# A change to a kernel

A Trainium2 kernel in raw Bass. Each change is traced through the code before it is run; then its result is given, and at the end why.

## The inputs

From the reference program:

~~~python
D_MODEL = 1024
BATCH = 1
SEQ = 256
DEPTH = 2
N_MIXERS = 2
N_A_LAYERS = (DEPTH + 1) // 2
N_B_LAYERS = DEPTH // 2
RMS_EPS = 1e-6
NEG_INF = -1e30
A_GROUPS = ((128, 1), (512, 4), (2048, 16))
A_N_GROUPS = len(A_GROUPS)
A_HEADS = 16
A_HEAD_DIM = D_MODEL // A_HEADS
A_WIDTH = A_HEADS * A_HEAD_DIM
A_IN_WIDTH = A_N_GROUPS * 3 * A_WIDTH
ROPE_THETA = 10000.0
B_HEADS = 4
B_KEY_DIM = D_MODEL // 2 // B_HEADS
B_VAL_DIM = D_MODEL // B_HEADS
B_QK_WIDTH = B_HEADS * B_KEY_DIM
B_V_WIDTH = B_HEADS * B_VAL_DIM
B_GATE_RANK = 16
B_GATE_TAU = 16.0
B_CHUNK = 64
B_IN_WIDTH = 2 * B_QK_WIDTH + 2 * B_V_WIDTH + 2 * B_GATE_RANK
FFN_HIDDEN = -(-8 * D_MODEL // (3 * 256)) * 256
DEPTH_2 = 1
CTX_LEN = 256
GRID_W = 64
ATTN_HEADS = 8
ATTN_KV_HEADS = 2
ATTN_GROUP = ATTN_HEADS // ATTN_KV_HEADS
HEAD_DIM = 128
ROPE_AXIS_DIM = HEAD_DIM // 2
Q_BLOCK = 128
GDN_HEADS = 8
GDN_DK = 128
GDN_DV = 128
GDN_CHUNK = 64
SHORT_CONV = 3
D_FF = 2816
FFN_CONV = 3
NORM_EPS = 1e-6
def setup_inputs(seed=0):
    out = dict(first_inputs(seed))
    for name, value in second_inputs(seed + 1).items():
        if name != "x":
            out[name + "_2"] = value
    return out
def setup_inputs(seed=0):
    import zlib
    import numpy as np
    out = dict(_drawn_inputs(seed))
    spreads = {}
    factors = {'a_q_norm': 8.0,
     'a_k_norm': 8.0,
     'b_gate_bias_f': 3.76,
     'b_gate_bias_b': 3.673,
     'b_out_norm': 15.504,
     'ctx_2': 19.087,
     'c_ctx_2': 10.196,
     'b_mod_2': 4.142,
     'q_norm_w_2': 200.0,
     'k_norm_w_2': 200.0,
     'a_log_2': 3.342,
     'gdn_norm_w_2': 41.039,
     'ffn_conv_b_2': 34.761}
    for name, (base, spread) in spreads.items():
        noise = np.random.default_rng([zlib.crc32(name.encode()), seed]).standard_normal(out[name].shape)
        drawn = base * np.exp(spread * noise) if base else spread * noise
        out[name] = jnp.asarray(drawn.astype(out[name].dtype))
    for name, factor in factors.items():
        out[name] = (out[name] * factor).astype(out[name].dtype)
    return out
~~~

## The kernel

This version passes the check below. Parts that the changes do not touch are left out, as marked.

~~~python
from contextlib import contextmanager
import concourse.bass as bass
from concourse import mybir
import numpy as np
F32 = mybir.dt.float32
F32R = mybir.dt.float32r
I32 = mybir.dt.int32
ALU = mybir.AluOpType
ACT = mybir.ActivationFunctionType
AX = mybir.AxisListType
P = 128
D = 1024
KT = D // P
SEQ = 256
TT = SEQ // P
EPS = 1e-6
CW = 512
HK = 4
# ... lines 19 to 31 left out
GDN_HEADS, GDN_D = 8, 128
NT2 = 4
LEVELS = (2, 4, 8, 16, 32, 64)
# ... lines 35 to 37 left out
def constants():
# ... lines 39 to 41 left out
    c["ident"] = np.eye(P, dtype=f32)
# ... lines 43 to 52 left out
    tok = by_class().reshape(TT, P).T.astype(f32)
# ... lines 54 to 58 left out
    tok = np.arange(SEQ).reshape(TT, P).T.astype(f32)
# ... lines 60 to 84 left out
        self.sem, self.by, self.n, self.counts = nc.alloc_semaphore("s_" + name), by, 0, newest
    def inc(self, ins):
        ins.then_inc(self.sem, 1)
        self.n += 1
        if self.counts:
            Signal.newest[self.by] = (self.sem, self.n)
# ... lines 91 to 93 left out
def bc(ap, axis, n):
# ... lines 95 to 97 left out
    return ap.to_broadcast(shape)
NRAW, NHI = 4, 3
class Weights:
# ... lines 101 to 130 left out
    def lo(self, h):
# ... lines 132 to 134 left out
        self.lo_ok.inc(dve.tensor_tensor(self.wlo[:, h % NRAW, 0:nk, :], self.raw[:, h % NRAW, 0:nk, :],
                                         self.whi[:, h % NHI, 0:nk, :].bitcast(F32), ALU.subtract))
# ... lines 137 to 156 left out
def build(nc, ins, out, const_at, vec_at, row_at):
    pe, act, dve, pool, sp = nc.tensor, nc.scalar, nc.vector, nc.gpsimd, nc.sync
    Signal.newest.clear()
    ts, as_, vs, gs = (Signal(nc, n, n + "_steps") for n in ("pe", "act", "dve", "pool"))
# ... lines 161 to 171 left out
    ps = nc.alloc_psum_tensor("ps", [P, 8, 512], F32)
# ... lines 173 to 219 left out
    ident = const("ident")
    W = Weights(nc, raw, whi, wlo)
    class Stage:
        def __init__(self):
            self.upto = [Signal.newest[e] for e in ("pe", "act", "dve", "pool") if e in Signal.newest]
        def meet(self, eng):
            for sem, n in self.upto:
                eng.wait_ge(sem, n)
    def xh(k, t0, t1, seq=0):
        return xs[:, 2 * seq, k, t0:t1]
    def xl(k, t0, t1, seq=0):
        return xs[:, 2 * seq + 1, k, t0:t1]
# ... lines 232 to 235 left out
    def keep_warm(bank, n):
        for _ in range(n):
            pe.matmul(ps[:, bank, :], ident, cst[:, 0:CW], start=True, stop=True)
# ... lines 239 to 244 left out
    def chunk_tok(chunk, banks, tiles=(0, 1), parts=(0, 1), keep=False):
        for s in parts:
# ... lines 247 to 250 left out
            for b, t in zip(banks, tiles):
                for k in range(HK):
                    kk, t0 = s * HK + k, (t % 2) * P
                    i_ = mm3(ps[:, b, :], xh(kk, t0, t0 + P, t // 2), xl(kk, t0, t0 + P, t // 2),
# ... lines 255 to 287 left out
    class Split:
# ... lines 289 to 304 left out
        def on_pe(self, groups=range(KT // 2)):
            for g in groups:
                for j in range(2):
                    for t in range(TT):
                        i_ = pe.transpose(ps[:, self.banks[g], (j * 2 + t) * P:(j * 2 + t + 1) * P], self.src(t, 2 * g + j), ident)
                xs_tr.inc(i_)
        def tile_on_pe(self, t):
            for k in range(KT):
# ... lines 313 to 317 left out
                i_ = pe.transpose(to, self.src(t, k), ident)
                if t and k % 2:
                    xs_tr.inc(i_)
        def on_act(self, groups=range(KT // 2)):
            for g in groups:
                hs = self.half(0, g)
                if self.shift is not None:
                    act.wait_ge(xs_mod.sem, self.mod0 + g + 1)
                    i_ = act.activation(hs, self.staged(g), ACT.Copy)
                else:
                    act.wait_ge(xs_tr.sem, self.tr0 + g + 1)
                    if self.scale is None and self.perm is None:
                        i_ = act.activation(hs, self.view(g), ACT.Copy)
                    else:
                        for k in range(2):
                            by = 1.0 if self.scale is None else self.scale[:, 2 * g + k:2 * g + k + 1]
                            i_ = act.activation(self.put(hs[:, k]), self.seen(self.view(g)[:, k]), ACT.Copy, scale=by)
                xs_hi.inc(i_)
        def on_dve(self, groups=range(KT // 2)):
# ... lines 337 to 344 left out
            for g in groups:
                hs, ls = self.half(0, g), self.half(1, g)
                dve.wait_ge(xs_hi.sem, self.hi0 + g + 1)
                if self.shift is not None:
                    i_ = dve.tensor_tensor(ls, self.staged(g), hs.bitcast(F32), ALU.subtract)
                elif self.scale is None and self.perm is None:
                    i_ = dve.tensor_tensor(ls, self.view(g), hs.bitcast(F32), ALU.subtract)
                else:
                    for k in range(2):
                        if self.scale is None:
                            i_ = dve.tensor_tensor(self.put(ls[:, k]), self.seen(self.view(g)[:, k]), self.put(hs[:, k].bitcast(F32)),
                                                   ALU.subtract)
                        else:
                            i_ = dve.scalar_tensor_tensor(self.put(ls[:, k]), self.seen(self.view(g)[:, k]), self.scale[:, 2 * g + k:2 * g + k + 1],
                                                          self.put(hs[:, k].bitcast(F32)), ALU.mult, ALU.subtract)
# ... lines 360 to 362 left out
    def first_norm(scale, chunk):
# ... lines 364 to 393 left out
        def on_pe():
            pe.wait_ge(first_in.sem, first_in.n)
            for _ in range(8):
                pe.matmul(ps[:, 0, 0:P], ident, ident, start=True, stop=True)
# ... lines 398 to 400 left out
            for _ in range(16):
                pe.matmul(ps[:, 0, 0:P], ident, ident, start=True, stop=True)
# ... lines 403 to 405 left out
    def last_tok(chunk, banks, seq):
        for t, b in enumerate(banks):
            for s, half in enumerate(chunk):
# ... lines 409 to 411 left out
                for k in range(HK):
                    kk, t0 = s * HK + k, t * P
                    i_ = mm3(ps[:, b, :], xh(kk, t0, t0 + P, seq), xl(kk, t0, t0 + P, seq), wh[:, k, :], wl[:, k, :], kk == 0, kk == KT - 1)
# ... lines 415 to 423 left out
    class Norm:
# ... lines 425 to 442 left out
        def split(self, last, ahead=None):
# ... lines 444 to 447 left out
            for t in range(TT):
                pe.wait_ge(st_ready.sem, self.ready[t])
                parts.tile_on_pe(t)
                if ahead is None:
                    keep_warm((self.bank + 4) % 8, (2, 2 if self.shift is None else 4)[t])
# ... lines 453 to 504 left out
    def narrow(srcs, raw_, halves, bank, n, m=32):
# ... lines 506 to 513 left out
        def on_dve():
            dve.wait_ge(nw_raw.sem, n_in)
            dve.wait_ge(nw_hi.sem, lo_at)
            nw_lo.inc(dve.tensor_tensor(halves[:, 1], raw_, halves[:, 0].bitcast(F32), ALU.subtract))
# ... lines 518 to 532 left out
    def ffn(up, down, nxt, norm, conv=None, gate=None, beside=None, at_=None, ahead=None, mod=None):
# ... lines 534 to 538 left out
        at_ = at_ or Stage()
# ... lines 540 to 584 left out
        def on_act():
            at_.meet(act)
# ... lines 587 to 616 left out
        def on_dve():
            at_.meet(dve)
            for ci in range(N_FFC):
# ... lines 620 to 648 left out
                ff_lo.inc(dve.tensor_tensor(hid[:, 1, ci * 2:ci * 2 + 2, :], val[:, par, :, :],
                                            hid[:, 0, ci * 2:ci * 2 + 2, :].bitcast(F32), ALU.subtract))
# ... lines 651 to 694 left out
    class Modulation:
        def __init__(self, chunks, slots, lat, ctx):
            self.chunks, self.at_, self.slots = chunks, Stage(), slots
# ... lines 698 to 709 left out
        def load(self):
            self.at_.meet(pool)
# ... lines 712 to 835 left out
    N_CH, N_U, N_P = 9, 2 * A_HEADS, A_HEADS // 2
    def layer_a(chunks, out_chunks, nxt, norm):
# ... lines 838 to 856 left out
        at_, rows_at, gs0 = Stage(), rows_in.n + 16, gs.n
# ... lines 858 to 881 left out
        def on_pe():
            at_.meet(pe)
# ... lines 884 to 887 left out
            def piece(j, t, s):
# ... lines 889 to 893 left out
                elif s == 0:
# ... lines 895 to 901 left out
            def transposed(p, i):
                if i:
                    pe.wait_ge(aa_q.sem, 2 * p + i)
                elif p:
                    pe.wait_ge(aa_k.sem, p)
                if p == 4 and i == 0:
                    keep_warm(4, 2)
                if p % 4 == 0:
                    pe.wait_ge(hr_out.sem, 6 if p == 0 else 12)
                for j in range(4):
                    n = 4 * i + j
                    i_ = pe.transpose(ps[:, 4, j * P:(j + 1) * P], q_k[:, n // 6, n % 6 // 2, n % 2, p * P:(p + 1) * P], ident)
# ... lines 914 to 929 left out
            def transposes(u):
# ... lines 931 to 933 left out
                for j in range(4):
                    i_ = pe.transpose(ps[:, 2, j * P:(j + 1) * P], E[:, u % 2, j * P:(j + 1) * P], ident)
# ... lines 936 to 951 left out
            for u in range(N_U):
                p, first = u // 4, u < N_U // 2
# ... lines 954 to 958 left out
                if first:
# ... lines 960 to 964 left out
                if first:
# ... lines 966 to 984 left out
        def on_act():
            at_.meet(act)
# ... lines 987 to 1021 left out
            for u in range(N_U):
# ... lines 1023 to 1036 left out
                first = u < N_U // 2
                if first:
# ... lines 1039 to 1047 left out
        def on_dve():
            at_.meet(dve)
# ... lines 1050 to 1115 left out
        def on_pool():
            at_.meet(pool)
# ... lines 1118 to 1138 left out
    lb_ln, lb_ex, lb_evac, lb_kt = (Signal(nc, "act", "b_" + n) for n in ("gate_ln", "decays", "evacuated", "kt"))
# ... lines 1140 to 1143 left out
    class GateWeights:
        def __init__(self):
# ... lines 1146 to 1149 left out
            self.end, self.rows_at, at_ = c.at, rows_in.n + 16, Stage()
            load, self.hi, self.lo, self.product, self.out_at = narrow([(w_in[:, 2 * QK + 2 * VW:], 0)], wz, wzs[0], 7, SEQ)
            at_.meet(act)
            load()
            load_row(self.gain, "b_out_norm")
            at_.meet(dve)
# ... lines 1156 to 1167 left out
    def layer_b(chunks, out_chunks, nxt_chunk, norm, gw):
# ... lines 1169 to 1183 left out
        at_ = Stage()
# ... lines 1185 to 1188 left out
        def project_pe():
            at_.meet(pe)
# ... lines 1191 to 1210 left out
        def project_act():
            at_.meet(act)
# ... lines 1213 to 1244 left out
        def scale_qk(h):
            hs = slice(h * SEQ, (h + 1) * SEQ)
            qd, kd, ke = qd_[h % 3], kd_[h % 2], ke_[h % 2]
            for d in range(2):
                dve.tensor_tensor(qd[:, d, :], qT[:, h, :], e1[:, d, hs], ALU.mult)
                dve.tensor_tensor(kd[:, d, :], kT_[:, h, :], e2[:, d, hs], ALU.mult)
                i_ = dve.tensor_tensor(ke[:, d, :], kT_[:, h, :], e3[:, d, hs], ALU.mult)
            lb_qk.inc(i_)
        def project_dve():
            at_.meet(dve)
# ... lines 1255 to 1289 left out
            for d in range(2):
                i_ = dve.tensor_tensor(e34[:, d], bc(last[d], 2, CHUNK), b4[:, d], ALU.subtract)
# ... lines 1292 to 1302 left out
        def left_pe(h):
            qd, kd, ke = qd_[h % 3], kd_[h % 2], ke_[h % 2]
            pe.wait_ge(lb_qk.sem, h + 1)
            for d in range(2):
                for t in range(TT):
                    i_ = pe.transpose(ps[:, 0, (2 * d + t) * P:(2 * d + t + 1) * P], ke[:, d, t * P:(t + 1) * P], ident)
# ... lines 1309 to 1340 left out
        S = c(2, NCH, GLA_DV)
# ... lines 1342 to 1344 left out
        def slot(d, j):
            return ps[:, 4 + d, j * SEQ:(j + 1) * SEQ] if j < 2 else ps[:, 2, d * SEQ:(d + 1) * SEQ]
        def o_at(h, t):
            return ps[:, 6 + h % 2, t * GLA_DV:(t + 1) * GLA_DV]
        def heads_pe():
            for h in range(GLA_HEADS):
# ... lines 1351 to 1353 left out
                for js in ((0, 1), (2,)):
                    if h == 0 and js == (2,):
                        pe.wait_ge(lb_evac.sem, 6)
                    for j in js:
                        for d in range(2):
                            n = j if d == 0 else NCH - 1 - j
                            i_ = pe.matmul(slot(d, j), kt[n % 2][:, d, n // 2, :], v[:, n // 2, hv], start=True, stop=True)
# ... lines 1361 to 1407 left out
        def states_dve(h):
            for j in range(NCH - 1):
# ... lines 1410 to 1413 left out
                for d in range(2):
                    n = j if d == 0 else NCH - 1 - j
                    to = n + 1 if d == 0 else n - 1
                    if j == 0:
                        i_ = dve.tensor_copy(S[:, d, to, :], slot(d, j))
                    else:
                        i_ = dve.scalar_tensor_tensor(S[:, d, to, :], S[:, d, n, :], dec[:, d, h * NCH + n:h * NCH + n + 1],
                                                      slot(d, j), ALU.mult, ALU.add)
# ... lines 1422 to 1452 left out
    class ContextNorm:
# ... lines 1454 to 1460 left out
        def on_pe(self, n):
            if n == 0:
                pe.wait_ge(md_out.sem, 12)
                for g in range(2):
                    for k in range(KT):
                        i_ = pe.matmul(ps[:, 2 * g + k // 4, (k % 4) * P:(k % 4 + 1) * P], gcol[:, g, k:k + 1].to_broadcast([P, P]),
                                       ident, start=True, stop=True)
# ... lines 1468 to 1504 left out
    def attention_2(chunks, nxt, o):
# ... lines 1506 to 1516 left out
        at_, rows_at, u0, x0 = Stage(), rows_in.n + 32, hr_sq.n, hr_xn.n
# ... lines 1518 to 1526 left out
        def on_pool():
            at_.meet(pool)
# ... lines 1529 to 1558 left out
        def on_pe():
            at_.meet(pe)
# ... lines 1561 to 1565 left out
            for g in range(KV2):
                for t in range(NT2):
                    i_ = pe.transpose(ps[:, g, t * P:(t + 1) * P], k[:, t, g * HD2:(g + 1) * HD2], ident)
# ... lines 1569 to 1582 left out
        def q_transposes(g):
            pe.wait_ge(hr_out.sem, out0 + 2 + g)
            pe.wait_ge(c2_k.sem, g)
            for t in range(TT):
                for h in range(GROUP2):
                    i_ = pe.transpose(ps[:, 4 * (1 - g) + t, h * P:(h + 1) * P], q[:, t, g * CW + h * P:g * CW + (h + 1) * P], ident)
# ... lines 1589 to 1596 left out
        def transposes(u):
# ... lines 1598 to 1601 left out
            for j in range(NT2):
                i_ = pe.transpose(ps[:, 4 + par, j * P:(j + 1) * P], E[:, par, j * P:(j + 1) * P], ident)
# ... lines 1604 to 1615 left out
        def on_act():
            at_.meet(act)
# ... lines 1618 to 1644 left out
        def on_dve():
            at_.meet(dve)
# ... lines 1647 to 1695 left out
    gi_y, gi_qkv, gi_sq = (Signal(nc, "act", "gdn_" + n) for n in ("conv_mid", "conv_out", "squares"))
    gi_z, gi_conv, gi_zf, gi_zl = (Signal(nc, "dve", "gdn_" + n) for n in ("conv_left", "conv", "gates", "lengths"))
    gi_len = Signal(nc, "pe", "gdn_lengths_sum")
    gs_len, gs_cols, gs_gl = (Signal(nc, "pe", "gdn_" + n) for n in ("len_cols", "gate_cols", "last_decays"))
    gs_beta, gs_ln, gs_rt, gs_eg, gs_ex = (Signal(nc, "act", "gdn_" + n) for n in ("beta", "softplus", "len_roots", "decays", "to_end"))
    gs_ss, gs_rows, gs_ends, gs_x, gs_sc = (Signal(nc, "dve", "gdn_" + n) for n in ("len_sums", "log_rows", "ends", "left", "columns"))
    def gdn_scalars(G, cols_, c, zf, zl, t1, t2):
        g, neg, dd, dk, egl, dif, kl, rq = cols_
        keep, E, na, ones = c(512), c(2, GDN_HEADS, NT2), c(8), c(P)
        ssq = c(2 * GDN_HEADS, NT2)
        bt, rn2 = c(2, GDN_HEADS, NT2), c(GDN_HEADS, NT2)
        ss = ps[:, 0, 0:64].rearrange("p (t n) -> p n t", t=NT2)
        tr = ps[:, 1, :].rearrange("p (t r) -> p r t", t=NT2)
        glp = ps[:, 2, 0:64].rearrange("p (d h t) -> p d h t", d=2, t=NT2)
        dt, a_log = vcol("gdn_rows")[0:64, 0:1], vcol("gdn_rows")[0:64, 1:2]
        def on_pe():
            pe.wait_ge(gi_conv.sem, 5)
            for t in range(NT2):
                i_ = pe.transpose(ps[:, 0, 16 * t:16 * t + 16], zl[0:16, t * P:(t + 1) * P], ident[0:16, 0:16])
            gs_len.inc(i_)
            pe.wait_ge(gs_beta.sem, 1)
            pe.wait_ge(gs_rows.sem, 1)
            for t in range(NT2):
                i_ = pe.transpose(ps[:, 1, t * P:(t + 1) * P], G[:, t * P:(t + 1) * P], ident)
            gs_cols.inc(i_)
            pe.wait_ge(gs_ends.sem, 1)
            gs_gl.inc(pe.matmul(ps[:, 2, 0:64], ones[0:64, :], E[0:64].rearrange("p d h t -> p (d h t)"), start=True, stop=True))
            keep_warm(3, 6)
        def act_1():
            as_.inc(act.activation(t2[0:64], zf[0:64], ACT.Abs, bias=dt))
            act.wait_ge(as_.sem, as_.n)
            as_.inc(act.activation(t2[0:64], t2[0:64], ACT.Exp, scale=-1.0))
            act.activation(na[0:64, 0:1], a_log, ACT.Exp)
            act.wait_ge(as_.sem, as_.n)
            gs_ln.inc(act.activation(t2[0:64], t2[0:64], ACT.Ln, bias=1.0))
            gs_beta.inc(act.activation(G[64:128], zf[64:128], ACT.Sigmoid))
        def act_2():
            act.wait_ge(gs_ss.sem, 1)
            act.activation(kl, ssq[:, GDN_HEADS:], ACT.Sqrt, bias=eps_col)
            gs_rt.inc(act.activation(rq, ssq[:, 0:GDN_HEADS, 0:TT], ACT.Sqrt, bias=eps_col))
            act.wait_ge(gs_x.sem, 1)
            act.activation(neg, g, ACT.Exp)
            act.activation(egl, glp, ACT.Exp)
            gs_ex.inc(act.activation(dif, dif, ACT.Exp))
        def dve_1():
            dve.memset(ones[0:64], 1.0)
            dve.memset(E[0:64], 0.0)
# ... lines 1743 to 1756 left out
            for d in range(2):
                r = slice(32 * d, 32 * d + 32)
                ends = G[r, P - 1::P] if d == 0 else G[r, 0::P]
                i_ = dve.tensor_tensor(E[r, d], bc(ends, 1, GDN_HEADS), bc(ident[r, 32 * d:32 * d + GDN_HEADS], 2, NT2), ALU.mult)
            gs_ends.inc(i_)
        def dve_2():
# ... lines 1763 to 1776 left out
            gs_x.inc(dve.tensor_tensor(dif, glp, g, ALU.subtract))
        def dve_3():
# ... lines 1779 to 1786 left out
            gs_sc.inc(dve.tensor_tensor(dif[:, 0], dd[:, 0], dd[:, 1], ALU.subtract))
        return on_pe, act_1, act_2, dve_1, dve_2, dve_3
    def gdn_inputs(chunks, qkv, G, cols_):
# ... lines 1790 to 1796 left out
        at_ = Stage()
# ... lines 1798 to 1810 left out
        def on_pe():
            at_.meet(pe)
            for ci in range(6):
                if ci >= 2:
                    pe.wait_ge(gi_conv.sem, ci - 1)
# ... lines 1816 to 1820 left out
                if ci == 4:
                    pe.wait_ge(gi_conv.sem, 4)
# ... lines 1823 to 1833 left out
        def on_act():
            at_.meet(act)
            for i, (ci, qs) in enumerate(pieces):
# ... lines 1837 to 1842 left out
                if ci == 4:
                    act.wait_ge(gi_conv.sem, 4)
                    nar_act()
                    for g in range(8):
                        act.wait_ge(gi_qkv.sem, 4)
# ... lines 1848 to 1857 left out
                if ci:
                    act.wait_ge(gi_conv.sem, ci)
                    act.wait_ge(gi_qkv.sem, ci)
# ... lines 1861 to 1866 left out
                act.wait_ge(gi_conv.sem, i + 1)
                q0, q1 = qs[0], qs[-1] + 1
                gi_qkv.inc(act.activation(qkv[:, ci * 4 + q0:ci * 4 + q1, 0:n * SEQ].rearrange("p b (s n) -> p b s n", s=n),
                                          y[:, q0:q1, 0:n], ACT.Silu))
        def on_dve():
            at_.meet(dve)
            gi_z.inc(dve.memset(wz, 0.0))
            for i, (ci, qs) in enumerate(pieces):
# ... lines 1875 to 1898 left out
                gi_conv.inc(dve.tensor_copy(y[:, q0:q1, 0:n, SEQ - 1:SEQ], z[:, q0:q1, 0:n, SEQ - 1:SEQ]))
# ... lines 1900 to 1903 left out
    gp_rows, gp_tr, gp_kk, gl_u, gl_y, gl_z, gr_ks, gr_xr, gr_kd, gr_rows, gr_o = (
        Signal(nc, "pe", "gdn_" + n) for n in ("row_sums", "transposed", "kk", "u", "y", "z", "ks", "xr", "kd", "q_rows", "o"))
    gp_sc, gp_kv, gp_dec, gl_ue, gl_ye, gr_d, gr_e, gr_oe = (
        Signal(nc, "act", "gdn_" + n) for n in ("scales", "kv", "decay", "u_out", "y_out", "delta", "q_decay", "o_out"))
    gp_arg, gp_n, gp_x, gl_x, gl_m, gl_f, gr_r, gr_s, gr_o2 = (
        Signal(nc, "dve", "gdn_" + n) for n in ("log_decay", "n_ready", "x_first", "x_level", "level", "x_last", "r", "state", "o_done"))
    gp_m1, gp_pt, gl_b, gr_q = (Signal(nc, "pool", "gdn_" + n) for n in ("n_first", "pt", "b_level", "q_scaled"))
    gm_in = Signal(nc, "dma", "gdn_masks_in")
    N_LS = 4 * len(LEVELS)
    def gdn_heads(qkv, G, cols_, masks, o, K, XN, XT, PT, t0, prep, rec, ring, ahead):
        g, neg, dd, dk, egl, dif, kl, rq = cols_
        arg, scl = prep(2, 512), prep(2, 512)
        R, D1, D2 = rec(512), rec(512), rec(512)
        Er = [R, D1]
        UT, VT, U, Y, BT = ring
        up, low = const("upper"), const("lower")
        lev1, lev = const("level1"), [const(f"level{b}") for b in LEVELS]
        at_ = Stage()
        four = "p (h t n) -> p h t n"
        def split4(a):
            return a.rearrange(four, h=2, t=TT)
        def m4(m):
            return bc(bc(m, 1, 2), 1, TT)
        def gi(G_):
            ph, b = G_ // 4, G_ % 4
            return ph, slice(2 * b, 2 * b + 2), slice(2 - 2 * ph, 4 - 2 * ph), (1 - ph) * SEQ
        def tok(j, h, off, t):
            return qkv[:, 8 * j + h, off + t * P:off + (t + 1) * P]
        def col4(a, d, G_):
            ph, hs, Ts, off = gi(G_)
            return bc(a[:, d, hs, Ts], 3, P)
        def chain(n):
            st, b = n // 4, n % 4
            out = []
            for d in range(2):
                t = st % 2 if d == 0 else 1 - st % 2
                for hh in range(2):
                    out.append((2 * d + hh, d, 2 * b + hh, st // 2, t, t + 2 - 2 * (st // 2)))
            return out
        def S(h, d):
            return qkv[:, h, SEQ + d * P:SEQ + (d + 1) * P]
        def slot(a, j):
            return a[:, j * P:(j + 1) * P]
        def qd(h, d, t):
            return tok(0, h, 0, t) if d == 0 else tok(1, h, SEQ, t)
        def pieces():
            out = []
            for n in range(8):
                out += [("ks", n)] * (n >= 4) + [("xr", n), ("kd", n)]
# ... lines 1953 to 1979 stand in the diff
                    for t in range(TT):
                        h = 2 * (Gn % 4) + hh
                        i_ = pe.matmul(slot(ps[:, 2, :], 2 * hh + t), tok(1, h, off, t), tok(1, h, off, t), start=True, stop=True)
                        if ph:
                            i_ = pe.matmul(slot(ps[:, 3, :], 2 * hh + t), tok(1, h, off, t), tok(0, h, off, t), start=True, stop=True)
                gp_kk.inc(i_)
            def recurrence(kind, n):
                if kind == "q":
                    pe.wait_ge(gr_s.sem, 8)
                    if n:
                        pe.wait_ge(gr_e.sem, n)
                    for d in range(2):
                        for hh in range(2):
                            r = 32 * d + 2 * n + hh
                            i_ = pe.matmul(ps[:, 6 + d, hh * SEQ:(hh + 1) * SEQ], ident[0:64, r:r + 1].to_broadcast([64, P]),
                                           G[0:64, 0:SEQ], start=True, stop=True)
                    gr_rows.inc(i_)
                    return
                for j, d, h, ph, t, T in chain(n):
                    if kind == "ks":
                        pe.wait_ge(gr_s.sem, n)
                        i_ = pe.matmul(slot(ps[:, 6, :], j), tok(1, h, SEQ, t), S(h, d), start=True, stop=True)
                    elif kind == "xr":
# ... lines 2003 to 2006 left out
                        i_ = pe.matmul(slot(ps[:, 7, :], j), (XT, XN)[d][0][:, h, t], tok(2, h, SEQ, t) if n < 4 else slot(R, j),
                                       start=True, stop=True)
                    else:
                        pe.wait_ge(gr_d.sem, n + 1)
                        if n:
                            pe.wait_ge(gr_s.sem, n)
                        i_ = pe.matmul(slot(ps[:, 6, :], j), K[0][:, h, t], slot(D2, j), start=True, stop=True)
                dict(ks=gr_ks, xr=gr_xr, kd=gr_kd)[kind].inc(i_)
            def levels(ph):
                L0 = N_LS * ph
                for s in range(N_LS + 2):
                    if s < N_LS:
                        pe.wait_ge(gl_m.sem, L0 + s + 1)
                        for j in range(4):
                            i_ = pe.transpose(slot(ps[:, s % 2, :], j), slot(UT[:, s % 2], j), ident)
# ... lines 2022 to 2027 stand in the diff
                            i_ = pe.matmul(slot(ps[:, 2 + q % 2, :], j), slot(BT[:, q % 2], j), slot(U[:, q % 2], j), start=True, stop=True)
                        gl_y.inc(i_)
                    if 0 <= s - 2 < N_LS:
                        q = s - 2
                        pe.wait_ge(gl_ye.sem, L0 + q + 1)
                        if q >= 2:
                            pe.wait_ge(gl_x.sem, L0 + q - 1)
                        for j in range(4):
                            i_ = pe.matmul(slot(ps[:, 4 + q % 2, :], j), slot(Y[:, q % 2], j), slot(VT[:, q % 4], j), start=True, stop=True)
                        gl_z.inc(i_)
                    if ph and s in steps:
                        recurrence(*steps[s])
            def outputs():
                for s in range(10):
                    if s < 8:
                        n = 8 + s
                        pe.wait_ge(gr_s.sem, 8 + max(s - 3, 0))
                        for j, d, h, ph, t, T in chain(n):
                            i_ = pe.matmul(slot(ps[:, s % 2, :], j), tok(1, h, 0, t), S(h, d), start=True, stop=True)
                        gr_ks.inc(i_)
                    if 0 <= s - 1 < 8:
                        q = s - 1
                        pe.wait_ge(gr_r.sem, 4 + q + 1)
                        for j, d, h, ph, t, T in chain(8 + q):
                            i_ = pe.matmul(slot(ps[:, 2 + q % 2, :], j), (XT, XN)[d][1][:, h, t], slot(Rl[q % 2], j), start=True, stop=True)
                        gr_xr.inc(i_)
                    if 0 <= s - 2 < 8:
                        q = s - 2
                        pe.wait_ge(gr_d.sem, 8 + q + 1)
                        if q >= 2:
                            pe.wait_ge(gr_oe.sem if q < 6 else gr_o2.sem, q - 1 if q < 6 else q - 5)
                        for j, d, h, ph, t, T in chain(8 + q):
                            pe.matmul(slot(ps[:, 6 + q % 2, :], j), qd(h, d, t), S(h, d), start=True, stop=False)
                            i_ = pe.matmul(slot(ps[:, 6 + q % 2, :], j), PT[d][:, h, t], slot(D1l[q % 2], j), start=False, stop=True)
                        gr_o.inc(i_)
                        if q < 4:
                            for j, d, h, ph, t, T in chain(8 + q):
                                i_ = pe.matmul(slot(ps[:, 4 + q % 2, :], j), K[1][:, h, t], slot(D2l[q % 2], j), start=True, stop=True)
# ... lines 2066 to 2078 stand in the diff
            pe.wait_ge(gl_f.sem, 8)
            pe.wait_ge(gp_pt.sem, 4)
            pe.wait_ge(gr_q.sem, 4)
            outputs()
        done = [a.rearrange("p h t n -> p (h t n)") for a in (K[0], XN[0])]
# ... lines 2084 to 2099 stand in the diff
                    for t in range(TT):
                        h, T = 2 * (Gn % 4) + hh, Ts.start + t
                        i_ = act.activation(tok(2, h, off, t), slot(ps[:, 5, :], 2 * hh + t), ACT.Copy, scale=kl[:, h, T:T + 1])
# ... lines 2103 to 2108 stand in the diff
                    if n:
                        act.wait_ge(gr_q.sem, n)
                    else:
                        act.wait_ge(gr_kd.sem, 8)
                    for d in range(2):
                        i_ = act.activation(Er[d], ps[:, 6 + d, :], ACT.Exp)
                    gr_e.inc(i_)
                elif kind == "xr":
                    act.wait_ge(gr_xr.sem, n + 1)
                    if n:
                        act.wait_ge(gr_kd.sem, n)
                    for j, d, h, ph, t, T in chain(n):
                        i_ = act.activation(slot(D2, j), slot(ps[:, 7, :], j), ACT.Copy, scale=dk[:, d, h, T:T + 1])
                    gr_d.inc(i_)
            def levels(ph):
                L0 = N_LS * ph
                for s in range(N_LS + 2):
                    if s < N_LS:
                        act.wait_ge(gl_u.sem, L0 + s + 1)
                        if s >= 2:
                            act.wait_ge(gl_y.sem, L0 + s - 1)
                        gl_ue.inc(act.activation(U[:, s % 2], ps[:, s % 2, :], ACT.Copy))
                    if 0 <= s - 1 < N_LS:
                        q = s - 1
                        act.wait_ge(gl_y.sem, L0 + q + 1)
                        if q >= 2:
                            act.wait_ge(gl_z.sem, L0 + q - 1)
                        gl_ye.inc(act.activation(Y[:, q % 2], ps[:, 2 + q % 2, :], ACT.Copy))
                    if ph and s in steps:
                        recurrence(*steps[s])
            def outputs():
                for s in range(8):
# ... lines 2141 to 2145 left out
                    for j, d, h, ph, t, T in chain(8 + s):
                        i_ = act.activation(slot(D1l[s % 2], j), slot(ps[:, 2 + s % 2, :], j), ACT.Copy, scale=dd[:, d, h, T:T + 1])
                        if s < 4:
                            i_ = act.activation(slot(D2l[s % 2], j), slot(ps[:, 2 + s % 2, :], j), ACT.Copy, scale=dk[:, d, h, T:T + 1])
                    gr_d.inc(i_)
                    q = s - 1
                    if 0 <= q < 4:
                        act.wait_ge(gr_o.sem, q + 1)
                        for j, d, h, ph, t, T in chain(8 + q):
                            i_ = act.activation(o[:, T, h * P:(h + 1) * P], slot(ps[:, 6 + q % 2, :], j), ACT.Copy, scale=rq[:, h, T:T + 1])
                        gr_oe.inc(i_)
                    if s in (4, 5):
                        act.wait_ge(gl_z.sem, 2 * N_LS)
                        W.hi(ahead[s - 4])
            for Gn in range(4):
                prepare(Gn)
            levels(0)
            act.wait_ge(gl_f.sem, 4)
            for Gn in range(4, 8):
                prepare(Gn)
            act.wait_ge(gp_n.sem, 8)
            levels(1)
            act.wait_ge(gl_f.sem, 8)
# ... lines 2169 to 2189 stand in the diff
                i_ = dve.tensor_tensor(nt, ps[:, 2, :], a, ALU.mult)
# ... lines 2191 to 2202 stand in the diff
                dve.wait_ge(gp_m1.sem, Gn + 1)
                gp_x.inc(dve.tensor_tensor(XT[ph][:, hs], m4(ident), XT[ph][:, hs], ALU.subtract))
            def level_masks(ph, s):
                Gn = 4 * ph + s % 4
                _, hs, Ts, off = gi(Gn)
                x = XT[ph][:, hs]
                dve.tensor_tensor(split4(UT[:, s % 2]), x, m4(masks[:, 2 * (s // 4), :]), ALU.mult)
                gl_m.inc(dve.tensor_tensor(split4(VT[:, s % 4]), x, m4(masks[:, 2 * (s // 4) + 1, :]), ALU.mult))
            def recurrence(kind, n):
                if kind == "ks":
                    dve.wait_ge(gr_ks.sem, n - 3)
                    dve.wait_ge(gr_s.sem, n)
                    for j, d, h, ph, t, T in chain(n):
                        i_ = dve.scalar_tensor_tensor(slot(R, j), slot(ps[:, 6, :], j), neg[:, d, h, T:T + 1], tok(2, h, SEQ, t), ALU.mult, ALU.add)
                    gr_r.inc(i_)
                elif kind == "kd":
                    dve.wait_ge(gr_kd.sem, n + 1)
                    states(n, ps[:, 6, :])
            def states(n, src):
                if n:
                    dve.wait_ge(gr_s.sem, n)
                for j, d, h, ph, t, T in chain(n):
                    if n < 4:
                        i_ = dve.tensor_copy(S(h, d), slot(src, j))
                    else:
                        i_ = dve.scalar_tensor_tensor(S(h, d), S(h, d), egl[:, d, h, T:T + 1], slot(src, j), ALU.mult, ALU.add)
                gr_s.inc(i_)
            def levels(ph):
                L0 = N_LS * ph
                dve.wait_ge(gp_x.sem, 4 * ph + 4)
                for s in range(N_LS + 2):
                    q = s - 2
                    if q >= 0:
                        hs = gi(4 * ph + q % 4)[1]
                        x = XT[ph][:, hs].rearrange("p h t n -> p (h t n)")
                        dve.wait_ge(gl_z.sem, L0 + q + 1)
                        gl_x.inc(dve.tensor_tensor(x, x, ps[:, 4 + q % 2, :], ALU.subtract))
                        dve.wait_ge(gl_x.sem, L0 + q + 1)
                    if s + 2 < N_LS:
                        dve.wait_ge(gl_u.sem, L0 + s + 1)
                        level_masks(ph, s + 2)
                    if q >= N_LS - 4:
                        dve.wait_ge(gl_b.sem, L0 + q + 1)
                        vs.inc(dve.tensor_tensor(XN[ph][:, hs], XT[ph][:, hs], m4(low), ALU.mult))
                        dve.wait_ge(vs.sem, vs.n)
                        gl_f.inc(dve.tensor_tensor(XT[ph][:, hs], XT[ph][:, hs], m4(up), ALU.mult))
                    if ph and s in steps:
                        recurrence(*steps[s])
            def outputs():
                for s in range(10):
                    if s < 8:
# ... lines 2254 to 2257 left out
                        for j, d, h, ph, t, T in chain(n):
                            i_ = dve.scalar_tensor_tensor(slot(Rl[s % 2], j), slot(ps[:, s % 2, :], j), neg[:, d, h, T:T + 1],
# ... lines 2260 to 2265 left out
                    if q >= 4:
                        dve.wait_ge(gr_o.sem, q + 1)
                        dve.wait_ge(gr_oe.sem, 4)
                        for j, d, h, ph, t, T in chain(8 + q):
                            ot = o[:, T, h * P:(h + 1) * P]
                            i_ = dve.scalar_tensor_tensor(ot, slot(ps[:, 6 + q % 2, :], j), rq[:, h, T:T + 1], ot, ALU.mult, ALU.add)
# ... lines 2272 to 2274 left out
            for Gn in range(4):
                prepare(Gn)
            levels(0)
            for Gn in range(4, 8):
                prepare(Gn)
            levels(1)
            dve.wait_ge(gl_z.sem, 2 * N_LS)
            outputs()
        def on_pool():
            at_.meet(pool)
            gm_in.inc_dma(pool.dma_start(masks.rearrange("p a b -> p (a b)"), ins["gdn_masks"]))
            def prepare(Gn):
                ph, hs, Ts, off = gi(Gn)
                pool.wait_ge(gp_n.sem, Gn + 1)
                pool.wait_ge(gp_sc.sem, Gn + 1)
                nt = XN[ph][:, hs].rearrange("p h t n -> p (h t n)")
# ... lines 2291 to 2298 stand in the diff
                if kind != "q":
                    return
                pool.wait_ge(gr_e.sem, n + 1)
                hs = slice(2 * n, 2 * n + 2)
                q_ = qkv[:, hs, 0:SEQ]
                gs.inc(pool.tensor_tensor(qkv[:, 8 + 2 * n:10 + 2 * n, SEQ:2 * SEQ], q_, Er[1].rearrange("p (h n) -> p h n", h=2), ALU.mult))
# ... lines 2305 to 2316 stand in the diff
                prepare(Gn)
            levels(0)
            for Gn in range(4, 8):
                prepare(Gn)
            levels(1)
        on_pe()
        on_act()
        on_dve()
        on_pool()
    c3_ev, c3_sq, c3_rt = (Signal(nc, "act", "z_" + n) for n in ("evacuated", "squares", "root"))
    c3_sum, c3_o = Signal(nc, "dve", "z_sum"), Signal(nc, "dve", "z_gated")
    def layer_c(akv, z_chunks, pa, pd, outs, qkv_chunks, nxt, norm):
        attn = Carve(start=arena_n - 2048)(TT, D)
        attention_2(akv, qkv_chunks[0], attn)
        c = Carve()
        qkv = c(24, CW)
# ... lines 2333 to 2339 left out
        XN = [c(GDN_HEADS, TT, P), slots(hi=2)(GDN_HEADS, TT, P)]
# ... lines 2341 to 2346 left out
        first = gdn.rearrange("p t n -> p (t n)")[:, 3 * CW:]
        r1, r2 = slots(hi=0), slots(hi=1)
        ring = (r1(2, CW), slots(1)(4, CW), r1(2, CW), r2(2, CW), r2(2, CW))
        gdn_heads(qkv, G, cols_, masks, gdn, K, XN, XT, PT, first, slots(0), slots(0), ring, z_chunks[0])
# ... lines 2351 to 2358 left out
        at_, gain_at = Stage(), rows_in.n + 16
        W.hold[z_chunks[0][0]], W.hold[z_chunks[0][1]], W.hold[z_chunks[1][0]] = Stage(), Stage(), at_
        W.hold[z_chunks[0][0]].upto = [(gp_n.sem, 8), (gp_m1.sem, 8), (gr_kd.sem, 8), (gr_q.sem, 4)]
        W.hold[z_chunks[0][1]].upto = [(gl_z.sem, 2 * N_LS)]
# ... lines 2363 to 2373 left out
        def gates_pe():
            xs_want[:] = [0, 0]
            for j in range(6):
                if j == 1:
                    at_.meet(pe)
# ... lines 2379 to 2407 left out
        def gates_act():
            at_.meet(act)
# ... lines 2410 to 2429 left out
        def gates_dve():
            at_.meet(dve)
# ... lines 2432 to 2497 left out
    assert const_at["ident"] == (0, P)
# ... lines 2499 to 2521 left out
    ffn(*N["ffn_a"], N["b_in"][0], Norm(3072, a_norm[:, 1, :]), beside=gw, at_=ffn_stage, mod=mod)
# ... lines 2523 to 2525 left out
    ctx_stage.meet(act)
# ... lines 2527 to 2557 left out
    last_stage.meet(act)
    last_norm.load()
    ffn(*N["ffn_c"], (), last_norm, conv, grow[:, 1, :])
    def on_sync():
        for h in range(len(W.src)):
            if h in W.hold:
                W.hold[h].meet(sp)
# ... lines 2565 to 2576 left out
def by_partition(v):
    a = np.asarray(v)
    a = a.reshape(-1, a.shape[-1] // P, P)
    return np.ascontiguousarray(a.reshape(-1, P).T)
# ... lines 2581 to 2604 left out
    arrays.update(consts=consts, vecs=vecs, rows=rows, a_mask=attention_masks(), gdn_masks=inverse_masks())
# ... lines 2606 to 2611 left out
~~~

## The check

Each version is built for the chip and then run in the instruction-level simulator with its race detector on. The run must end, and the outputs must be finite and agree with the reference within bounds. A version can fail by a data race, a semaphore race, a deadlock, NaN or inf, wrong values, a read of memory that it has not written, or a refusal by the build. The simulator fills memory that was never written with NaN and refuses most reads of bytes that still belong to an earlier tile.

## Change 1, to the kernel above

~~~diff
--- before.py
+++ after.py
@@ -1953,27 +1953,38 @@
             return out + [("q", b) for b in range(4)]
         steps = dict(enumerate(pieces()))
         def on_pe():
-            at_.meet(pe)
-            def prepare(Gn):
-                ph, hs, Ts, off = gi(Gn)
-                if Gn:
-                    pe.wait_ge(gp_arg.sem, Gn)
+            def row_sums(Gn):
+                off, b = gi(Gn)[3], 6 * (Gn % 2)
+                if Gn >= 2:
+                    pe.wait_ge(gp_arg.sem, Gn - 1)
                 for d in range(2):
                     for hh in range(2):
                         r = 32 * d + 2 * (Gn % 4) + hh
-                        i_ = pe.matmul(ps[:, d, hh * SEQ:(hh + 1) * SEQ], ident[0:64, r:r + 1].to_broadcast([64, P]),
+                        i_ = pe.matmul(ps[:, b + d, hh * SEQ:(hh + 1) * SEQ], ident[0:64, r:r + 1].to_broadcast([64, P]),
                                        G[0:64, off:off + SEQ], start=True, stop=True)
                 gp_rows.inc(i_)
+            def prepare(Gn):
+                ph, hs, Ts, off = gi(Gn)
+                if Gn == 0:
+                    pe.wait_ge(gs_x.sem, 1)
+                    row_sums(0)
+                    pe.wait_ge(gi_conv.sem, 6)
+                    pe.wait_ge(gi_qkv.sem, 5)
+                elif Gn == 4:
+                    row_sums(4)
+                    pe.wait_ge(gl_f.sem, 4)
                 if Gn:
                     pe.wait_ge(gp_kv.sem, Gn)
-                if Gn == 4:
-                    pe.wait_ge(gl_f.sem, 4)
                 for hh in range(2):
                     for t in range(TT):
                         h = 2 * (Gn % 4) + hh
                         pe.transpose(slot(ps[:, 4, :], 2 * hh + t), tok(1, h, off, t), ident)
                         i_ = pe.transpose(slot(ps[:, 5, :], 2 * hh + t), tok(2, h, off, t), ident)
                 gp_tr.inc(i_)
+                if Gn == 0:
+                    at_.meet(pe)
+                if Gn % 4 < 3:
+                    row_sums(Gn + 1)
                 if Gn:
                     pe.wait_ge(gp_n.sem, Gn)
                 for hh in range(2):
@@ -2022,6 +2033,9 @@
                         gl_u.inc(i_)
                     if 0 <= s - 1 < N_LS:
                         q = s - 1
+                        if q == 0:
+                            pe.wait_ge(gp_n.sem, 4 * ph + 4)
+                            pe.wait_ge(gp_kv.sem, 4 * ph + 4)
                         pe.wait_ge(gl_ue.sem, L0 + q + 1)
                         pe.wait_ge(gl_b.sem, L0 + q + 1)
                         for j in range(4):
@@ -2066,13 +2080,13 @@
                             gr_kd.inc(i_)
             for Gn in range(4):
                 prepare(Gn)
-            keep_warm(7, 5)
-            pe.wait_ge(gp_kv.sem, 4)
+            pe.wait_ge(gp_arg.sem, 4)
+            keep_warm(7, 2)
             levels(0)
             for Gn in range(4, 8):
                 prepare(Gn)
-            keep_warm(7, 6)
-            pe.wait_ge(gp_kv.sem, 8)
+            pe.wait_ge(gp_arg.sem, 8)
+            keep_warm(7, 2)
             levels(1)
             pe.wait_ge(gr_e.sem, 4)
             keep_warm(7, 2)
@@ -2084,16 +2098,19 @@
         Rl, D1l, D2l = ([done[j // 2][:, (j % 2) * 1024 + q * CW:(j % 2) * 1024 + (q + 1) * CW] for q in range(2)] for j in range(3))
         def on_act():
             at_.meet(act)
-            def prepare(Gn):
-                ph, hs, Ts, off = gi(Gn)
+            def scales(Gn):
+                Ts = gi(Gn)[2]
                 if Gn >= 2:
                     act.wait_ge(gp_m1.sem, Gn - 1)
-                    act.wait_ge(gp_n.sem, Gn - 1)
                 for hh in range(2):
                     for t in range(TT):
                         h, T = 2 * (Gn % 4) + hh, Ts.start + t
                         i_ = act.activation(slot(scl[:, Gn % 2], 2 * hh + t), up, ACT.Identity, scale=dif[:, 0, h, T:T + 1], bias=dd[:, 1, h, T:T + 1])
                 gp_sc.inc(i_)
+            def prepare(Gn):
+                ph, hs, Ts, off = gi(Gn)
+                if Gn % 4 == 0:
+                    scales(Gn)
                 act.wait_ge(gp_tr.sem, Gn + 1)
                 act.activation(K[ph][:, hs].rearrange("p h t n -> p (h t n)"), ps[:, 4, :], ACT.Copy)
                 for hh in range(2):
@@ -2103,6 +2120,8 @@
                 gp_kv.inc(i_)
                 act.wait_ge(gp_arg.sem, Gn + 1)
                 gp_dec.inc(act.activation(arg[:, Gn % 2], arg[:, Gn % 2], ACT.Exp))
+                if Gn % 4 < 3:
+                    scales(Gn + 1)
             def recurrence(kind, n):
                 if kind == "q":
                     act.wait_ge(gr_rows.sem, n + 1)
@@ -2169,21 +2188,24 @@
             outputs()
         def on_dve():
             at_.meet(dve)
-            def prepare(Gn):
+            def decays(Gn):
                 ph, hs, Ts, off = gi(Gn)
-                a = arg[:, Gn % 2]
+                a, b = arg[:, Gn % 2], 6 * (Gn % 2)
                 dve.wait_ge(gp_rows.sem, Gn + 1)
                 if Gn:
-                    dve.wait_ge(gp_n.sem, Gn)
-                vs.inc(dve.tensor_tensor(split4(t0), split4(ps[:, 0, :]), col4(g, 0, Gn), ALU.subtract))
+                    dve.wait_ge(gp_arg.sem, Gn)
+                vs.inc(dve.tensor_tensor(split4(t0), split4(ps[:, b, :]), col4(g, 0, Gn), ALU.subtract))
                 dve.wait_ge(vs.sem, vs.n)
+                if Gn >= 2:
+                    dve.wait_ge(gp_n.sem, Gn - 1)
                 for hh in range(2):
                     for t in range(TT):
                         h, T, j = 2 * (Gn % 4) + hh, Ts.start + t, 2 * hh + t
-                        i_ = dve.scalar_tensor_tensor(slot(a, j), slot(ps[:, 1, :], j), g[:, 1, h, T:T + 1], slot(t0, j), ALU.subtract, ALU.min)
+                        i_ = dve.scalar_tensor_tensor(slot(a, j), slot(ps[:, b + 1, :], j), g[:, 1, h, T:T + 1], slot(t0, j), ALU.subtract, ALU.min)
                 gp_arg.inc(i_)
-                if Gn % 4:
-                    first(Gn - 1)
+            def matrices(Gn):
+                ph, hs, Ts, off = gi(Gn)
+                a = arg[:, Gn % 2]
                 dve.wait_ge(gp_dec.sem, Gn + 1)
                 dve.wait_ge(gp_kk.sem, Gn + 1)
                 nt = XN[ph][:, hs].rearrange("p h t n -> p (h t n)")
@@ -2191,12 +2213,20 @@
                 if ph:
                     i_ = dve.tensor_tensor(PT[0][:, hs].rearrange("p h t n -> p (h t n)"), ps[:, 3, :], a, ALU.mult)
                 gp_n.inc(i_)
+            def prepare(Gn):
+                ph = Gn // 4
+                decays(Gn)
+                if Gn % 4:
+                    matrices(Gn - 1)
+                if Gn % 4 >= 2:
+                    first(Gn - 2)
+                    if Gn == 2:
+                        dve.wait_ge(gm_in.sem, 16)
+                    dve.wait_ge(gp_x.sem, Gn - 1)
+                    level_masks(ph, Gn % 4 - 2)
                 if Gn % 4 == 3:
-                    if ph == 0:
-                        dve.wait_ge(gm_in.sem, 16)
-                    dve.wait_ge(gp_x.sem, 4 * ph + 2)
-                    level_masks(ph, 0)
-                    level_masks(ph, 1)
+                    matrices(Gn)
+                    first(Gn - 1)
                     first(Gn)
             def first(Gn):
                 ph, hs, Ts, off = gi(Gn)
@@ -2291,8 +2321,18 @@
                 gs.inc(pool.tensor_tensor(nt, nt, scl[:, Gn % 2], ALU.mult))
                 pool.wait_ge(gs.sem, gs.n)
                 gp_m1.inc(pool.tensor_tensor(XT[ph][:, hs], XN[ph][:, hs], m4(lev1), ALU.mult))
-                if ph:
+                if Gn % 4 == 2:
+                    below(ph, 0)
+            def below(ph, s):
+                hs = gi(4 * ph + s % 4)[1]
+                if s >= 2:
+                    pool.wait_ge(gl_y.sem, N_LS * ph + s - 1)
+                gl_b.inc(pool.tensor_tensor(split4(BT[:, s % 2]), XN[ph][:, hs], m4(lev[s // 4]), ALU.mult))
+            def triangles(i):
+                hs = gi(4 + i // 2)[1]
+                if i % 2 == 0:
                     gs.inc(pool.tensor_tensor(PT[1][:, hs], PT[0][:, hs], m4(low), ALU.mult))
+                else:
                     pool.wait_ge(gs.sem, gs.n)
                     gp_pt.inc(pool.tensor_tensor(PT[0][:, hs], PT[0][:, hs], m4(up), ALU.mult))
             def recurrence(kind, n):
@@ -2305,12 +2345,11 @@
                 pool.wait_ge(gs.sem, gs.n)
                 gr_q.inc(pool.tensor_tensor(q_, q_, Er[0].rearrange("p (h n) -> p h n", h=2), ALU.mult))
             def levels(ph):
-                L0 = N_LS * ph
                 for s in range(N_LS):
-                    hs = gi(4 * ph + s % 4)[1]
-                    if s >= 2:
-                        pool.wait_ge(gl_y.sem, L0 + s - 1)
-                    gl_b.inc(pool.tensor_tensor(split4(BT[:, s % 2]), XN[ph][:, hs], m4(lev[s // 4]), ALU.mult))
+                    if s:
+                        below(ph, s)
+                    if ph and s % 2 and s < 16:
+                        triangles(s // 2)
                     if ph and s in steps:
                         recurrence(*steps[s])
             for Gn in range(4):
~~~

### Trace

1. The hunks, in order.
 - PE: `row_sums(Gn)` is split out. It writes banks 0,1 (even Gn) or 6,7 (odd), guarded by `gp_arg`. For Gn 0 it runs before `at_.meet(pe)`, behind `gs_x`; the transposes (banks 4,5) run behind `gi_conv` 6 and `gi_qkv` 5.
 - PE `levels`: `gp_n` and `gp_kv` waits move to q == 0, before banks 2 and 4 are written.
 - PE main: `gp_arg` 4 / 8 comes before `keep_warm(7, 2)`.
 - ACT: `scales` runs one group ahead. Its `gp_n` wait is dropped; `gp_m1` stays.
 - ACT: `scales(Gn + 1)` follows `gp_dec`.
 - DVE: `decays`/`matrices` are split; `first` and `level_masks` are reordered.
 - Pool: `below(ph, 0)` runs in `prepare` of Gn%4 == 2; `triangles` moves into `levels(1)`.
 - Pool `levels`: s starts `below` at 1; triangles run at odd s < 16.

2. Early PE work. Is `row_sums(0)` safe in banks 0,1 before the stage? G rows are complete, because the scalar code on PE already waited `gs_rows`. `gs_x` ends `dve_2`, so DVE reads of banks 0,1 issued up to there are done. ACT's printed reads are `ssq` in SBUF and `glp` in bank 2, which `kk(0)` touches only after `at_.meet(pe)`. Whether `dve_3` reads `tr` lies in lines left out. For the transposes, `gi_qkv` 5 covers blocks 0 to 19, and group 0 needs 8, 9, 16 and 17. The projection banks are left out too. No fault is visible in print.

3. PSUM rotation. `row_sums(2)` rewrites 0,1 after `gp_arg` 1, `row_sums(3)` rewrites 6,7 after `gp_arg` 2, and `row_sums(7)` follows `gp_arg` 6. `row_sums(4)` follows `levels(0)`, whose last trips waited `gl_ue` for q = 23, so the ACT reads of banks 0,1 are done. `keep_warm(7, 2)` follows `gp_arg` 4 or 8, after the DVE reads of bank 7. U writes 0,1 after the same wait. Y writes bank 2 only after `gp_n` 4ph+4, and Z writes bank 4 after `gp_kv` 4ph+4. Transposes of group 4 follow `gl_f` 4, hence the Z reads. `kk(4)` follows `gl_ye` for q = 23. The PSUM page's rule, that two engines must not touch one bank and quadrant together, is met by these waits.

4. Deadlock, phase 0. DVE `decays(1)` needs `gp_rows` 2, which PE gives inside `prepare(0)` before kk(0). `matrices(0)` needs `gp_dec` 1 and `gp_kk` 1, both available, so `gp_n` 1 follows. Pool gives `gp_m1` 1, and ACT's `scales(2)` passes. PE `prepare(2)` gives rows 4 after `gp_arg` 2. DVE `prepare(3)` runs `matrices(2)`, `first(1)`, `level_masks(0, 1)`, `matrices(3)`, `first(2)`, `first(3)`. Pool `prepare(2)` needs `gp_n` 3 and `prepare(3)` needs `gp_n` 4, both issued before the DVE waits on `gp_m1` 3 and 4. The chain advances; phase 1 is the same with 4 added.

5. Counts. `gp_x` is waited at Gn-1: 1, 2, then 5, 6, each preceded by that many `first` calls. `gl_b` receives one from `below(ph, 0)` plus 23 from the loop, 24 per phase. `gp_pt` gets an increment at i = 1, 3, 5, 7, so 4, as PE awaits. Triangles end at s = 15, before the "q" pieces at s = 20 to 23. `triangles(0)` reads PT[0] after `prepare(7)` waited `gp_n` 8.

6. Reused ring buffers. Does `below(1, 0)` overwrite BT[:,0] while PE reads it for s = 22 of phase 0? Pool has by then waited `gp_n` 5, which needs `gp_kk` 5, issued by PE after all of `levels(0)`; PE matmuls complete in program order. UT and VT are rewritten after DVE waited the last `gl_z` of phase 0. `gm_in` 16 precedes the first use of `masks`. `t0` is guarded by `gp_arg` Gn and `arg` by `gp_n` Gn-1.

7. `scl` on its own. `scales(Gn)` rewrites slot Gn%2 after `gp_m1` Gn-1, so Pool has consumed group Gn-2. That closes reuse by ACT's own scales.

8. Does anything else occupy those bytes? The call passes `slots(0), slots(0)` as `prep` and `rec`. `arg, scl = prep(2, 512), prep(2, 512)` takes 2048 columns; `R, D1, D2 = rec(512), rec(512), rec(512)` takes 1536. One weight slot holds HK * CW = 2048 columns, and `slots(1)(4, CW)` already fills the next. So both carvings start at the same slot: R is arg[0], D1 is arg[1], D2 is scl[0]. The definition of `slots` is left out, but the hold list for `z_chunks[0][0]`, namely `gp_n` 8, `gp_m1` 8, `gr_kd` 8, `gr_q` 4, names the last users of arg, scl, D2 and Er as one slot.

9. What then orders D2's first write after the last read of scl[0]? The read is Pool's `pool.tensor_tensor(nt, nt, scl[:, Gn % 2], ALU.mult)` at Gn = 6, completed by `gp_m1` 7. The write is ACT's `act.activation(slot(D2, j), ...)` in xr 0, at s = 0 of `levels(1)`. ACT's guard is `act.wait_ge(gp_n.sem, 8)`.
 Before the change, DVE `prepare(7)` ran `first(6)`, which waits `gp_m1` 7, ahead of the product that gives `gp_n` 8. So `gp_n` 8 implied that scl[0] was free, and the phase-1 `gl_m` did as well.
 After it, `prepare(7)` runs `decays(7)`, `matrices(6)`, `first(5)` (waits `gp_m1` 6), `level_masks(1, 1)`, `matrices(7)` giving `gp_n` 8, and only then `first(6)`. `gp_n` 8 now implies `gp_m1` 6 alone.

10. Is there another path? ACT's last `scales(7)` waits `gp_m1` 6. At s = 0 it waits `gl_u` 25, then `gr_xr` 1. PE reaches these after `gp_arg` 8 and `gl_m` 25; the latter now comes from DVE `prepare(6)`. PE's new `gp_n`/`gp_kv` waits and its `gl_b` wait belong to s = 1, after xr 0. Lines 2003 to 2006 inside "xr" are left out; any printed chain to `gp_m1` 7 is absent. R and D1 are safe: R is first written by DVE, whose own arg reads precede it with waits on its own `gl_x` between, and D1 comes with the late "q" pieces, behind ACT's wait for `gp_n` 8, which covers DVE's last arg read.

11. In time, Pool's read starts after `gp_n` 7 and several DVE operations stand between that and `gp_n` 8, so values would probably be right. Engines are independent and only semaphores order them, as the Trainium skill's architecture page says, and the race detector asks for that order.

12. Weighing. PSUM, counts and progress close on printed waits. The remaining fault is Pool reading scl[0] for group 6 against ACT writing D2 over it, with no semaphore between since `matrices(7)` moved before `first(6)`. The doubt is in the hidden `slots` and xr lines. The expected result is a reported data race.

Verdict before the run: it fails with a data race (chance of passing: 25 in 100).

### Result

The version failed with a data race.

~~~text
RaceCondition: Single-core race (core 0)
WRITE(spare_65) without proper synchronization with prior op READ(spare_65) which is Pool instruction #197, but this WRITE is only synchronized with Pool instructions through #196.
Prior Instruction I-12996 :  PL TensorTensor wait:S[s_gdn_scales]>=7 out=[dt.float32@spare_65_set+9216:[[14336, 128], [1, 512]]] in=[dt.float32@spare_65_set+9216:[[14336, 128], [1, 512]], dt.float32@spare_65_set+5120:[[14336, 128], [1, 512]]] op=AluOpType.mult  update:S[s_pool_steps]++1
Current Instruction I-12008 : ACT Activation wait:S[s_gdn_xr]>=1 out=[dt.float32@spare_65_set+5120:[[14336, 128], [1, 128]]] in=[dt.float32@ps_set+3584:[[4096, 128], [1, 128]], 0, dt.float32@wide_64_set+28866:[[31864, 128], [1, 1]], 0] func=ActivationFunctionType.Copy 
~~~

## Trying a fix

Step 9 found this fault. Pool I-12996, #197, waits `s_gdn_scales` 7, so it reads `scl[0]` for group 6; ACT I-12008 writes `D2` from bank 7 (3584 = 7 * 512) at the same offset 5120, ordered only through #196. ACT needs `gp_m1` 7 before `levels(1)`.

~~~diff
--- before.py
+++ after.py
@@ -2184,4 +2184,5 @@
                 prepare(Gn)
             act.wait_ge(gp_n.sem, 8)
+            act.wait_ge(gp_m1.sem, 7)
             levels(1)
             act.wait_ge(gl_f.sem, 8)
~~~

`gp_m1` 7 follows Pool's wait on its own scaling product, so the read of `scl[0]` is complete before ACT enters `levels(1)` and writes `D2`. Pool reaches it from `gp_n` 7 and `gp_sc` 7, both issued without ACT's later work, so no cycle arises. `R` and `D1` cover only `arg`, whose last reads precede `gp_n` 8, and no count changes. The risk is a later fault that the first hid, perhaps around `triangles` or in left-out lines. Chance of passing: 87 in 100.

The patched version passed the check.

The pass confirms that `act.wait_ge(gp_m1.sem, 7)` closes the race and that neither a deadlock nor a second fault stood behind it; the patched version was not run on a chip. It cures the fault and keeps the whole change. It also makes ACT's first `gl_ue` copy of phase 1 wait, which this race does not require. The wait could stand in "xr" at n = 0. That `R` and `D1` cover `arg` rests on the left-out `slots`.

## Why change 1 failed

Deciding rule, from the code: a write into a shared slot must be ordered after the last read of its old contents; where that read runs on another engine, the order must come from a semaphore wait, direct or through a chain of waits. Before the change, `first(6)` stood ahead of the increment that ACT waits for, and so protected the slot by implication.

A chip is exposed too: by the architecture page the engines synchronise only through semaphores, so a late Pool read could take D2 values into XN.

The trace in hindsight. The forecast was right. Steps 8 to 10 decided it, and they hold. Step 1 says that the `gp_n` and `gp_kv` waits move to q == 0, but in the diff only the `gp_kv` wait moves and the `gp_n` wait there is new; the verdict does not rest on it. Step 8 inferred the overlap of D2 and `scl[0]` with `slots` left out; the common offset in the message settles it. Step 10 left lines 2003 to 2006 open; the message shows that they supply no ordering to #197. Step 2 rested on left-out lines for the early transposes and `dve_3`; the patched version keeps that code and passed, which settles it for the checker only. Step 11's guess that values would probably be right was not run.

To carry over. When a wait on one engine is moved behind the increment that another engine relies on, recheck every buffer whose reuse that increment protected by implication, including buffers carved under different names from one slot.
